# A change to a kernel

A Trainium2 kernel in raw Bass. Each change is traced through the code before it is run; then its result is given, and at the end why.

## The inputs

From the reference program:

~~~python
D_MODEL = 1024
BATCH = 1
SEQ = 512
DEPTH = 1
N_ATTN_HEADS = 8
ATTN_HEAD_DIM = 64
ATTN_WIDTH = N_ATTN_HEADS * ATTN_HEAD_DIM
MOBA_BLOCK = 256
MOBA_TOPK = 3
MOBA_QCHUNK = 64
ROPE_THETA = 10000.0
N_MLSTM_HEADS = 4
MLSTM_HEAD_DIM = 128
MLSTM_WIDTH = N_MLSTM_HEADS * MLSTM_HEAD_DIM
MLSTM_CHUNK = 64
MLSTM_CONV = 4
D_FF = 2816
FFN_CONV = 3
D_IN = 3 * ATTN_WIDTH + 4 * MLSTM_WIDTH + 2 * N_MLSTM_HEADS + 2 * D_MODEL
EPS = 1e-6
NEG = -1e30
kernel_name = "hybrid_moba_mlstm_convglu_block"
_drawn_inputs = setup_inputs
def setup_inputs(seed: int = 0) -> dict:
    key = jax.random.key(seed)
    ks = jax.random.split(key, 16)
    def nrm(k, shape, scale):
        return jax.random.normal(k, shape, jnp.float32) * scale
    x = nrm(ks[0], (BATCH, SEQ, D_MODEL), 1.0)
    positions = jnp.broadcast_to(jnp.arange(SEQ, dtype=jnp.int32), (BATCH, SEQ))
    return {
        "x": x,
        "positions": positions,
        "norm_mix_g": 1.0 + nrm(ks[1], (DEPTH, D_MODEL), 0.02),
        "w_in": nrm(ks[2], (DEPTH, D_MODEL, D_IN), D_MODEL ** -0.5),
        "conv_mlstm": nrm(ks[3], (DEPTH, MLSTM_CONV, 2 * MLSTM_WIDTH), MLSTM_CONV ** -0.5),
        "i_bias": nrm(ks[4], (DEPTH, N_MLSTM_HEADS), 0.1),
        "f_bias": 3.0 + nrm(ks[5], (DEPTH, N_MLSTM_HEADS), 0.5),
        "mlstm_norm_g": 1.0 + nrm(ks[6], (DEPTH, MLSTM_WIDTH), 0.02),
        "w_branch_attn": nrm(ks[7], (DEPTH, ATTN_WIDTH, D_MODEL), ATTN_WIDTH ** -0.5),
        "w_branch_mlstm": nrm(ks[8], (DEPTH, MLSTM_WIDTH, D_MODEL), MLSTM_WIDTH ** -0.5),
        "w_out": nrm(ks[9], (DEPTH, D_MODEL, D_MODEL), D_MODEL ** -0.5),
        "norm_ffn_g": 1.0 + nrm(ks[10], (DEPTH, D_MODEL), 0.02),
        "w_up": nrm(ks[11], (DEPTH, D_MODEL, 2 * D_FF), D_MODEL ** -0.5),
        "conv_ffn": nrm(ks[12], (DEPTH, FFN_CONV, 2 * D_FF), FFN_CONV ** -0.5),
        "w_down": nrm(ks[13], (DEPTH, D_FF, D_MODEL), D_FF ** -0.5),
        "norm_final_g": 1.0 + nrm(ks[14], (D_MODEL,), 0.02),
    }
def setup_inputs(seed=0):
    import zlib
    import numpy as np
    out = dict(_drawn_inputs(seed))
    spreads = {}
    factors = {'norm_mix_g': 4.526,
     'i_bias': 8.0,
     'mlstm_norm_g': 8.0,
     'norm_ffn_g': 4.043,
     'norm_final_g': 2.876}
    for name, (base, spread) in spreads.items():
        noise = np.random.default_rng([zlib.crc32(name.encode()), seed]).standard_normal(out[name].shape)
        drawn = base * np.exp(spread * noise) if base else spread * noise
        out[name] = __import__('jax').numpy.asarray(drawn.astype(out[name].dtype))
    for name, factor in factors.items():
        out[name] = (out[name] * factor).astype(out[name].dtype)
    return out
~~~

## The kernel

This version passes the check below. Parts that the changes do not touch are left out, as marked.

~~~python
from contextlib import ExitStack
import numpy as np
import concourse.bass as bass
from concourse import mybir
P = 128
F32 = mybir.dt.float32
F32R = mybir.dt.float32r
BF16 = mybir.dt.bfloat16
I32 = mybir.dt.int32
ALU = mybir.AluOpType
ACT = mybir.ActivationFunctionType
AX_X = mybir.AxisListType.X
SEQ, D = 512, 1024
NT = SEQ // P
KT = D // P
AH, AD = 8, 64
MH, MD = 4, 128
BW = 512
FF = 2816
NF = FF // P
GROUP = (12, 10)
EPS = 1e-6
NEG = -1e30
COL_IF = 7 * BW
COL_GA = COL_IF + 2 * MH
COL_GM = COL_GA + D
LOAD = 2048
TWO_PI = 6.283185307179586
ROUND = 1.5 * 2.0 ** 23
U_QA, U_KA, U_VA, U_QM, U_KM, U_VM, U_OM, U_GA0, U_GM0, U_GA1, U_B0, U_GM1, U_B1, U_O0, U_O1 = range(15)
N_UP = (2 * (U_O1 + 1), 2 * (U_O1 + 1) + GROUP[0] + GROUP[0] // 2)
N_DOWN = (N_UP[0] + GROUP[0], N_UP[1] + GROUP[1])
# ... lines 33 to 36 left out
def split_12bit(value, parts):
    out = []
    for _ in range(parts):
        e = int(np.floor(np.log2(abs(value)))) - 11
        q = round(value / 2.0 ** e) * 2.0 ** e
        out.append(q)
        value -= q
    return out
# ... lines 45 to 103 left out
        first = g * GROUP[0]
# ... lines 105 to 111 left out
def build(nc, x, positions, norm_mix_g, w_in, conv_mlstm, i_bias, f_bias, mlstm_norm_g, w_branch_attn,
# ... lines 113 to 116 left out
    w_in2 = w_in[0].rearrange("(k p) c -> p k c", p=P)
# ... lines 118 to 123 left out
    with ctx:
        base = [-(-nc.sbuf_base // 64) * 64]
        ctx.enter_context(nc.sbuf_tensor("arena", [P, (nc.sbuf_usable_end - base[0] - 64) // 4], F32))
# ... lines 127 to 131 left out
        def place(name, shape, dt, at):
            return nc.alloc_sbuf_tensor_at(name, shape, dt, offset=at)
        raw = place("w_raw", [P, 2, LOAD], F32, region(16384))
        w_hi = place("w_hi", [P, 4, LOAD], F32R, region(32768))
        w_lo = place("w_lo", [P, 4, LOAD], F32R, region(32768))
        at_h = region(32768)
        hT_hi = place("hT_hi", [P, KT, SEQ], F32R, at_h)
        hT_lo = place("hT_lo", [P, KT, SEQ], F32R, at_h + 16384)
# ... lines 140 to 142 left out
        x_sb = place("x_sb", [P, NT, D], F32, at_x)
# ... lines 144 to 150 left out
        at_a = region(16384)
        qT = place("qT", [P, 4, SEQ], F32, at_a)
        kT = place("kT", [P, 4, SEQ], F32, at_a + 8192)
        hmT_hi = place("hmT_hi", [P, 4, SEQ], F32R, at_a)
# ... lines 155 to 161 stand in the diff
        at_c = region(16384)
        rp = place("rp", [P, 2, 2, BW], F32, at_c)
        qr = place("qr", [P, 2, BW], F32, at_c + 8192)
        cosT = place("cosT", [P, NT, 32], F32, at_c + 12288)
# ... lines 166 to 171 left out
        trig = place("trig", [P, 8, P], F32, at_d)
# ... lines 173 to 176 left out
        wif_hi = place("wif_hi", [P, KT, P], F32R, at_e)
        wif_lo = place("wif_lo", [P, KT, P], F32R, at_e + 4096)
# ... lines 179 to 182 left out
        act_hi = place("act_hi", [P, GROUP[0], SEQ], F32R, at_b)
        act_lo = place("act_lo", [P, GROUP[0], SEQ], F32R, at_b + GROUP[0] * SEQ * 4)
# ... lines 185 to 193 left out
        ident = small("ident", [P, P], F32)
# ... lines 195 to 202 left out
        par_b = small("par_b", [P, 88], F32)
        wif_raw = small("wif_raw", [P, KT, 8], F32)
        stg_a = place("stg_a", [96, P], F32, at_d + 4096)
        stg_b = place("stg_b", [88, P], F32, at_d + 4608)
        pos_i = small("pos_i", [P, NT], I32)
        pos_f = small("pos_f", [P, NT], F32)
        invf = small("invf", [P, 32], F32)
        bias_if = small("bias_if", [36, 1], F32)
        ss = small("ss", [P, 16], F32)
        var = small("var", [P, 4], F32)
        seed_i = small("seed_i", [P, 4], I32)
        rstd = small("rstd", [P, 4], F32)
# ... lines 215 to 230 left out
        ps = ctx.enter_context(nc.psum_tensor("ps", [P, 8, 512], F32))
        def sem(name):
            return ctx.enter_context(nc.semaphore(name))
        bank_full = [sem(f"bank_full{b}") for b in range(8)]
        bank_free = [sem(f"bank_free{b}") for b in range(8)]
        raw_loaded = [sem(f"raw_loaded{i}") for i in range(2)]
        hi_ready, lo_ready = sem("hi_ready"), sem("lo_ready")
        x_loaded = [sem(f"x_loaded{t}") for t in range(NT)]
        x_again = sem("x_again")
        params_loaded, pos_loaded, wif_loaded = sem("params_loaded"), sem("pos_loaded"), sem("wif_loaded")
        gf_loaded, out_stored = sem("gf_loaded"), sem("out_stored")
# ... lines 242 to 248 stand in the diff
        max_ready, pv_done, tok_ready, at_hi_ready, atT_ready = (
            sem("max_ready"), sem("pv_done"), sem("tok_ready"), sem("at_hi_ready"), sem("atT_ready"))
        conv_tap, conv_tanh, conv_done = sem("conv_tap"), sem("conv_tanh"), sem("conv_done")
        ones_col = sem("ones_col")
        o_tanh, o_ready = sem("o_tanh"), sem("o_ready")
        em_ready, decay_ready, hm_raw, hm_sq, hm_ready = (
            sem("em_ready"), sem("decay_ready"), sem("hm_raw"), sem("hm_sq"), sem("hm_ready"))
        hm_hi_ready, hmT_ready = sem("hm_hi_ready"), sem("hmT_ready")
        m32_ready, mrg_hi_ready, mrg_ready = sem("m32_ready"), sem("mrg_hi_ready"), sem("mrg_ready")
        glu_tap, glu_silu, glu_prod, glu_hi, act_ready = (
            sem("glu_tap"), sem("glu_silu"), sem("glu_prod"), sem("glu_hi"), sem("act_ready"))
        down_used = sem("down_used")
        final_sq, out_ready = sem("final_sq"), sem("out_ready")
        dve_step, act_step, pool_step = sem("dve_step"), sem("act_step"), sem("pool_step")
        def wait_full(eng, tag):
            bank, _, full = plan[tag]
            eng.wait_ge(bank_full[bank], full)
# ... lines 266 to 268 left out
        def wait_bank(eng, tag):
            bank, k, _ = plan[tag]
            if k:
                eng.wait_ge(bank_free[bank], k)
        def B(tag):
            return ps[:, plan[tag][0], :]
        def fullsem(tag):
            return bank_full[plan[tag][0]]
        def freesem(tag):
            return bank_free[plan[tag][0]]
        class Steps:
# ... lines 280 to 285 left out
            def link(self, ins):
                self.eng.wait_ge(self.s, self.mark(ins))
        UNIT_LAST = {}
        for u in range(U_GA1 + 1):
            UNIT_LAST[u] = ("block", 4 * u + 3)
        UNIT_LAST[U_B0], UNIT_LAST[U_GM1], UNIT_LAST[U_B1] = ("y", 3, 1), ("gate", 3), ("y", 7, 1)
        UNIT_LAST[U_O0], UNIT_LAST[U_O1] = ("out", 3, 0), ("out", 3, 1)
        def wait_slot(eng, n):
# ... lines 294 to 299 stand in the diff
            for g in range(2):
                if N_UP[g] <= m < N_DOWN[g]:
                    wait_full(eng, ("up", g * GROUP[0] + m - N_UP[g], 1))
                    return
                last = N_DOWN[g] + GROUP[g] // 2 - 1
                if N_DOWN[g] <= m < last:
                    eng.wait_ge(down_used, (GROUP[0] // 2 - 1) * g + m - N_DOWN[g] + 1)
# ... lines 307 to 312 left out
        def _(sp):
            def load(n, parts, wait=True):
                if n >= 2 and wait:
                    sp.wait_ge(lo_ready, n - 1)
                for k, (src, shape) in enumerate(parts):
                    dst = raw[:, n % 2, k * 1024:(k + 1) * 1024].rearrange("p (k c) -> p k c", k=shape)
                    sp.dma_start(dst, src).then_inc(raw_loaded[n % 2], 16)
            def rect(w, k0, c0, cols):
                k = 1024 // cols
                return [(w[:, k0 + i * k:k0 + (i + 1) * k, c0:c0 + cols], k) for i in range(2)]
            def unit(u, w, c0):
                for half in range(2):
# ... lines 325 to 333 stand in the diff
            unit(U_GM0, w_in2, COL_GM)
            unit(U_GA1, w_in2, COL_GA + BW)
            load(2 * U_B0, rect(w_ba, 0, 0, BW))
            load(2 * U_B0 + 1, rect(w_bm, 0, 0, BW))
# ... lines 338 to 342 left out
            for g in range(2):
                with sp.Fori(0, GROUP[g] // 2) as it:
                    for j in range(2):
# ... lines 346 to 348 left out
                        for s in range(2):
                            dst = raw[:, n % 2, s * 1024:(s + 1) * 1024].rearrange("p (k c) -> p k c", k=KT)
                            sp.dma_start(dst, w_up2[:, :, bass.ds(col + s * FF, P)]).then_inc(raw_loaded[n % 2], 16)
# ... lines 352 to 354 left out
            for t in range(NT):
                sp.wait_ge(out_ready, t + 1)
                sp.dma_start(out_v[:, t, :], out_sb[:, t, :]).then_inc(out_stored, 16)
            sp.wait_ge(out_stored, 16 * NT)
# ... lines 359 to 369 stand in the diff
            steps.link(pool.tensor_copy(ident_b[:, :], ident[:, :]))
            steps.link(pool.affine_select(out=mask_ts[:, :], in_=mask_ts[:, :], compare_op=ALU.is_ge, fill=NEG,
                                          base=0, pattern=[[-1, P]], channel_multiplier=1))
# ... lines 373 to 378 stand in the diff
            pool.dma_start(x2[:, :, :], x_v).then_inc(x_again, 16)
            wait_full(pool, ("up", NF - 1, 1))
            pool.dma_start(gF[:, :], norm_final_g.partition_broadcast(P)).then_inc(gf_loaded, 16)
        @block.scalar
        def _(act):
# ... lines 384 to 399 stand in the diff
                act.activation(w_hi[:, n % 4, :], raw[:, n % 2, :], ACT.Copy).then_inc(hi_ready, 1)
            def norm_square(stage, t):
                if stage == 1:
                    act.wait_ge(x_loaded[t], 16)
                    src = x_sb
                else:
# ... lines 406 to 414 stand in the diff
                    wait_freed(act, (f"norm{stage}", t, j))
                    act.activation(hT_hi[:, 4 * j:4 * j + 4, t * P:(t + 1) * P], h32[:, t % 2, j, :, :],
# ... lines 417 to 428 stand in the diff
            act.wait_ge(wif_zeroed, 1)
            act.activation(wif_hi[:, :, 0:4], wif_raw[:, :, 0:4], ACT.Copy)
            act.activation(wif_hi[:, :, 32:36], wif_raw[:, :, 4:8], ACT.Copy).then_inc(wif_hi_ready, 1)
            act.wait_ge(angles_ready, 1)
            act.activation(cosT[:, :, :], trig[:, 1, :].rearrange("p (t c) -> p t c", t=NT), ACT.Sin, scale=TWO_PI)
            act.activation(sinT[:, :, 0, :], trig[:, 0, :].rearrange("p (t c) -> p t c", t=NT), ACT.Sin, scale=-TWO_PI)
            act.activation(sinT[:, :, 1, :], trig[:, 0, :].rearrange("p (t c) -> p t c", t=NT), ACT.Sin,
                           scale=TWO_PI).then_inc(trig_ready, 1)
# ... lines 437 to 552 left out
            def merge_hi(n):
                act.wait_ge(m32_ready, n + 1)
                dst = (mrg_hi0, mrg_hi1)[n // 4]
                act.activation(dst[:, n % 4, :], prob[:, n % 2, :], ACT.Copy, scale=0.5).then_inc(mrg_hi_ready, 1)
# ... lines 557 to 560 left out
            for m in range(4):
                wait_full(act, ("gate", m))
                if m == 0:
                    act.wait_ge(m32_ready, 4)
# ... lines 565 to 581 stand in the diff
            def glu(g, f, n, bank_at, it):
                f0 = g * GROUP[0]
                for s in range(2):
                    bank, _, full = plan[("up", f, s)]
                    act.wait_ge(bank_full[bank], 2 * it + full)
# ... lines 587 to 601 left out
            for g in range(2):
                f0, n0 = g * GROUP[0], N_UP[g]
                first = 0
                if g == 0:
                    for j in range(4):
                        glu(g, f0 + j, n0 + j, None, 0)
                    first = 4
                loops = (GROUP[g] - first) // 4
# ... lines 610 to 623 left out
        def _(dve):
            steps = Steps(dve, dve_step)
            link, mark = steps.link, steps.mark
            def split_lo(n):
                dve.wait_ge(hi_ready, n + 1)
                dve.tensor_tensor(w_lo[:, n % 4, :], raw[:, n % 2, :], w_hi[:, n % 4, :].bitcast(F32),
                                  ALU.subtract).then_inc(lo_ready, 1)
            def rsqrt(sums, count, cols):
                v, y, t = var[:, 0:cols], rstd[:, 0:cols], newt[:, 0:cols]
                link(dve.tensor_scalar(v, sums, 1.0 / count, EPS, ALU.mult, ALU.add))
                link(dve.tensor_scalar(seed_i[:, 0:cols], v.bitcast(I32), 1, None, ALU.logical_shift_right))
                link(dve.tensor_scalar(y.bitcast(I32), seed_i[:, 0:cols], -1.0, float(0x5F3759DF), ALU.mult, ALU.add))
                for _ in range(3):
# ... lines 637 to 654 stand in the diff
            def norm_lo(stage, t):
                for j in range(2):
                    dve.wait_ge(h_hi_ready, 8 * (stage - 1) + 2 * t + j + 1)
# ... lines 658 to 708 stand in the diff
                              ALU.subtract).then_inc(wif_ready, 1)
            split_lo(2)
            split_lo(3)
            dve.wait_ge(trig_ready, 1)
            def rope(c):
                t, tag, b = c % NT, ("block", c), c % 2
                wait_full(dve, tag)
                src = B(tag).rearrange("p (h s c) -> p h s c", h=AH, s=2)
# ... lines 717 to 721 left out
                for s in range(2):
                    sb = sinT[:, t, s, :].unsqueeze(1).to_broadcast([P, AH, 32])
                    ins = dve.tensor_tensor(m2[:, :, s, :], src[:, :, 1 - s, :], sb, ALU.mult)
# ... lines 725 to 773 left out
            def decay_mask(i):
# ... lines 775 to 780 left out
                ins = dve.tensor_tensor(em[:, 0, :].rearrange("p (h t) -> p h t", h=MH),
# ... lines 782 to 810 left out
            def mlstm_norm(i):
# ... lines 812 to 814 left out
                for h in range(MH):
                    sl = slice(h * P, (h + 1) * P)
                    ins = dve.scalar_tensor_tensor(em[:, 1, sl], em[:, 1, sl], rstd[:, h:h + 1], o_sig[:, i, sl],
# ... lines 818 to 829 left out
            for c in range(NBLK):
# ... lines 831 to 835 left out
                if 12 <= c < 20:
# ... lines 837 to 839 left out
                    for sh in (1, 2, 3):
                        ins = dve.scalar_tensor_tensor(a[:, sh:], B(tag)[:, 0:SEQ - sh], tap_m(3 - sh, m), a[:, sh:],
# ... lines 842 to 880 left out
            def merge(n):
                ga = (gate_a0, gate_a1)[n // 4][:, n % 4, :]
                if n == 0:
                    wait_freed(dve, ("block", 39))
                if n == 4:
                    wait_freed(dve, ("gate", 3))
                for s, gt in ((0, ga), (1, gate_m[:, n % 4, :])):
                    tag = ("y", n, s)
                    wait_full(dve, tag)
                    dst = (prob, probT)[s][:, n % 2, :]
                    dve.scalar_tensor_tensor(dst, gt, 1.0, B(tag), ALU.add, ALU.mult).then_inc(freesem(tag), 1)
                wait_freed(dve, ("y", n, 0))
                wait_freed(dve, ("y", n, 1))
                dve.tensor_tensor(prob[:, n % 2, :], prob[:, n % 2, :], probT[:, n % 2, :], ALU.add).then_inc(m32_ready, 1)
                dve.wait_ge(mrg_hi_ready, n + 1)
                hi, lo = ((mrg_hi0, mrg_lo0), (mrg_hi1, mrg_lo1))[n // 4]
                dve.scalar_tensor_tensor(lo[:, n % 4, :], prob[:, n % 2, :], 0.5, hi[:, n % 4, :].bitcast(F32),
                                         ALU.mult, ALU.subtract).then_inc(mrg_ready, 1)
            for n in range(4):
                merge(n)
            split_lo(2 * U_B0 + 4)
# ... lines 902 to 936 stand in the diff
            split_lo(2 * U_O1 + 5)
            def glu(g, f, n, it, step):
                f0 = g * GROUP[0]
                banks = [plan[("up", f, s)] for s in range(2)]
                for sh in (1, 2):
                    for s in range(2):
# ... lines 943 to 947 left out
                        ins = dve.scalar_tensor_tensor(a[:, sh:], ps[:, banks[s][0], 0:SEQ - sh],
# ... lines 949 to 959 left out
                sl = bass.ds(4 * it + (f - f0), 1)
                dve.tensor_tensor(act_lo[:, sl, :], sil[:, f % 2:f % 2 + 1, :], act_hi[:, sl, :].bitcast(F32),
                                  ALU.subtract).then_inc(act_ready, 1)
            for g in range(2):
                f0, n0 = g * GROUP[0], N_UP[g]
                first = 0
                if g == 0:
# ... lines 967 to 969 left out
                    first = 4
                loops = (GROUP[g] - first) // 4
                with dve.Fori(0, loops) as it:
                    for j in range(4):
                        glu(g, f0 + first + j, n0 + first + j, it, 8 * it + (steps.n + 2 * j))
                steps.n += 8 * loops
# ... lines 976 to 982 stand in the diff
                    for n in range(2):
                        tag = ("down", g, t, n)
                        wait_full(dve, tag)
                        sl = x2[:, t, n * 512:(n + 1) * 512]
                        if g == 1:
                            wait_freed(dve, ("down", 0, t, n))
                        else:
                            wait_freed(dve, ("out", t, n))
                        dve.tensor_tensor(sl, B(tag), sl, ALU.add).then_inc(freesem(tag), 1)
                    if g == 1:
                        dve.wait_ge(final_sq, t + 1)
                        rsqrt(ss[:, t:t + 1], D, 1)
                        if t == 0:
# ... lines 996 to 1001 stand in the diff
                pe.matmul(dst, l_hi, r_hi, start=start, stop=False)
                pe.matmul(dst, l_hi, r_lo, start=False, stop=False)
                return pe.matmul(dst, l_lo, r_hi, start=False, stop=stop)
            def wslice(n, cols):
                k = LOAD // cols
                return [w[:, n % 4, :].rearrange("p (k c) -> p k c", k=k) for w in (w_hi, w_lo)]
            def token_block(tag, u, t, src=None):
                wait_bank(pe, tag)
                for k in range(KT):
# ... lines 1011 to 1016 stand in the diff
                        lh, ll = hT_hi[:, k, sl], hT_lo[:, k, sl]
                    else:
                        lh, ll = src(k, t)
                    ins = mm3(B(tag), lh, ll, wh[:, k % 4, :], wl[:, k % 4, :], k == 0, k == KT - 1)
                ins.then_inc(fullsem(tag), 1)
            def feature_block(tag, u, m):
                wait_bank(pe, tag)
                for k in range(KT):
                    n = 2 * u + k // 4
                    if k % 4 == 0:
                        pe.wait_ge(lo_ready, n + 1)
                    wh, wl = wslice(n, 512)
                    sl = slice(m * P, (m + 1) * P)
                    ins = mm3(B(tag), wh[:, k % 4, sl], wl[:, k % 4, sl], hT_hi[:, k, :], hT_lo[:, k, :],
# ... lines 1031 to 1043 stand in the diff
            pe.transpose(ps[:, 6, 0:96], stg_a[:, :], ident[0:96, 0:96])
            pe.transpose(ps[:, 6, 96:184], stg_b[:, :], ident[0:88, 0:88]).then_inc(stage_T, 1)
            norm_T(1, 0)
            pe.wait_ge(consts, 2)
            def score(g):
                i, hp = g // 4, g % 4
                n = (i + 1) * P
# ... lines 1051 to 1122 left out
            def m_T(i):
# ... lines 1124 to 1126 left out
                for k in range(4):
                    ins = pe.transpose(B(tag)[:, k * P:(k + 1) * P], em[:, 1, k * P:(k + 1) * P], ident[:, :])
                ins.then_inc(fullsem(tag), 1)
            for c in range(NBLK):
# ... lines 1131 to 1140 stand in the diff
                    token_block(tag, u, m)
                if 1 <= c <= 8:
                    rt = ("rope", c - 1)
                    wait_bank(pe, rt)
                    if c == 1:
                        pe.wait_ge(params_ready, 2)
                    pe.wait_ge(rope_done, c)
                    for k in range(4):
                        ins = pe.transpose(B(rt)[:, k * P:(k + 1) * P], qr[:, (c - 1) % 2, k * P:(k + 1) * P], ident[:, :])
                    ins.then_inc(fullsem(rt), 1)
# ... lines 1151 to 1185 left out
            def branches(u, n):
                m = n % 4
                for s, (src_hi, src_lo) in enumerate(((atT_hi, atT_lo), (hmT_hi, hmT_lo))):
# ... lines 1189 to 1196 left out
                    wh, wl = wslice(2 * u + s, 512)
                    sl = slice(m * P, (m + 1) * P)
                    for k in range(4):
                        ins = mm3(B(tag), wh[:, k, sl], wl[:, k, sl], src_hi[:, k, :], src_lo[:, k, :], k == 0, k == 3)
                    ins.then_inc(fullsem(tag), 1)
# ... lines 1202 to 1204 left out
                feature_block(("gate", m), U_GM1, m)
            for n in range(4, 8):
                branches(U_B1, n)
            def merged(k, t):
# ... lines 1209 to 1222 stand in the diff
                    bank, k0, _ = plan[("up", f, s)]
                    pe.wait_ge(bank_free[bank], 2 * it + k0)
                    wh, wl = [w[:, n % 4, s * 1024:(s + 1) * 1024].rearrange("p (k c) -> p k c", k=KT) for w in (w_hi, w_lo)]
                    for k in range(KT):
# ... lines 1227 to 1261 stand in the diff
    import numpy as _np
    import concourse.bacc as _bacc
    from concourse import mybir as _mybir
    from concourse.bass_utils import run_bass_kernel_spmd as _run
# ... lines 1266 to 1273 left out
    args.append(nc.dram_tensor("inv_freq", freq.shape, _mybir.dt.float32, kind="ExternalInput").ap())
# ... lines 1275 to 1278 left out
~~~

## The check

Each version is built for the chip and then run in the instruction-level simulator with its race detector on. The run must end, and the outputs must be finite and agree with the reference within bounds. A version can fail by a data race, a semaphore race, a deadlock, NaN or inf, wrong values, a read of memory that it has not written, or a refusal by the build. The simulator fills memory that was never written with NaN and refuses most reads of bytes that still belong to an earlier tile.

## Change 1, to the kernel above

~~~diff
--- before.py
+++ after.py
@@ -155,7 +155,8 @@
         hmT_lo = place("hmT_lo", [P, 4, SEQ], F32R, at_a + 8192)
         x2 = place("x2", [P, NT, D], F32, at_a)
         at_b = region(16384)
-        xs = place("xs", [P, 2, D], F32, at_b)
+        sq = place("sq", [P, D], F32, at_b)
+        diag = place("diag", [P, NT, P], F32, at_b + 4096)
         h32 = place("h32", [P, 2, 2, 4, P], F32, at_b + 8192)
         atT_hi = place("atT_hi", [P, 4, SEQ], F32R, at_b)
         atT_lo = place("atT_lo", [P, 4, SEQ], F32R, at_b + 8192)
@@ -242,7 +243,7 @@
         consts = sem("consts")
         wif_zeroed, wif_hi_ready, wif_ready = sem("wif_zeroed"), sem("wif_hi_ready"), sem("wif_ready")
         stage_T, params_ready = sem("stage_T"), sem("params_ready")
-        sumsq_ready, xs_ready, h_hi_ready, hT_ready = sem("sumsq_ready"), sem("xs_ready"), sem("h_hi_ready"), sem("hT_ready")
+        sumsq_ready, diag_ready, h_hi_ready, hT_ready = sem("sumsq_ready"), sem("diag_ready"), sem("h_hi_ready"), sem("hT_ready")
         angles_ready, trig_ready = sem("angles_ready"), sem("trig_ready")
         rope_done = sem("rope_done")
         f_row, f_abs, f_ln, rows_ready, expm_ready = sem("f_row"), sem("f_abs"), sem("f_ln"), sem("rows_ready"), sem("expm_ready")
@@ -294,6 +295,9 @@
             m = n - 4
             if m < 0:
                 return
+            if m in (2 * U_B0, 2 * U_B1):
+                wait_full(eng, ("y", 3 if m == 2 * U_B0 else 7, 0))
+                return
             if m < N_UP[0]:
                 wait_full(eng, UNIT_LAST[m // 2])
                 return
@@ -325,9 +329,10 @@
                     load(2 * u + half, rect(w, 4 * half, c0, BW))
             sp.dma_start(x_sb[:, 0, :], x_v[:, 0, :]).then_inc(x_loaded[0], 16)
             load(0, rect(w_in2, 0, 0, BW))
-            load(1, rect(w_in2, 4, 0, BW))
             for t in range(1, NT):
                 sp.dma_start(x_sb[:, t, :], x_v[:, t, :]).then_inc(x_loaded[t], 16)
+                if t == 1:
+                    load(1, rect(w_in2, 4, 0, BW))
             for u in range(U_KA, U_OM + 1):
                 unit(u, w_in2, u * BW)
             unit(U_GA0, w_in2, COL_GA)
@@ -359,11 +364,21 @@
         @block.gpsimd
         def _(pool):
             steps = Steps(pool, pool_step)
-            pool.memset(wif_hi[:, :, :].bitcast(F32), 0.0)
-            pool.memset(wif_lo[:, :, :].bitcast(F32), 0.0).then_inc(wif_zeroed, 1)
             steps.link(pool.memset(ident[:, :], 0.0))
             pool.affine_select(out=ident[:, :], in_=ident[:, :], compare_op=ALU.not_equal, fill=1.0, base=0,
                                pattern=[[-1, P]], channel_multiplier=1).then_inc(consts, 1)
+            pool.dma_start(stg_a[16:48, :], conv_mlstm[0].rearrange("j (c p) -> (j c) p", p=P)).then_inc(params_loaded, 16)
+            pool.dma_start(stg_a[48:52, :], mlstm_norm_g[0].rearrange("(k p) -> k p", p=P)).then_inc(params_loaded, 16)
+            pool.dma_start(stg_a[52:96, :], conv_ffn[0, 2].rearrange("(c p) -> c p", p=P)).then_inc(params_loaded, 16)
+            pool.dma_start(stg_b[:, :], conv_ffn[0, 0:2].rearrange("j (c p) -> (j c) p", p=P)).then_inc(params_loaded, 16)
+            pool.dma_start(pos_i[:, :], positions.rearrange("o (t p) -> p (o t)", p=P),
+                           allow_slow_non_contiguous=True).then_inc(pos_loaded, 16)
+            pool.dma_start(invf[:, :], inv_freq[0].partition_broadcast(P)).then_inc(pos_loaded, 16)
+            pool.dma_start(bias_if[0:4, :], i_bias.rearrange("o h -> h o")).then_inc(pos_loaded, 16)
+            pool.dma_start(bias_if[32:36, :], f_bias.rearrange("o h -> h o")).then_inc(pos_loaded, 16)
+            pool.dma_start(wif_raw[:, :, :], w_in2[:, :, COL_IF:COL_IF + 8]).then_inc(wif_loaded, 16)
+            pool.memset(wif_hi[:, :, :].bitcast(F32), 0.0)
+            pool.memset(wif_lo[:, :, :].bitcast(F32), 0.0).then_inc(wif_zeroed, 1)
             pool.memset(mask_ts[:, :], 0.0)
             pool.memset(mask_st[:, :], 0.0)
             pool.wait_ge(consts, 1)
@@ -373,6 +388,34 @@
             steps.link(pool.affine_select(out=mask_st[:, :], in_=mask_st[:, :], compare_op=ALU.is_ge, fill=NEG,
                                           base=0, pattern=[[1, P]], channel_multiplier=-1))
             pool.memset(ones_r[:, :], 1.0).then_inc(consts, 1)
+            ang, a_hi, a_lo, acc, t0, t1 = (trig[:, s, :] for s in (2, 3, 4, 0, 5, 6))
+            pool.wait_ge(pos_loaded, 64)
+            steps.link(pool.tensor_copy(pos_f[:, :], pos_i[:, :]))
+            steps.link(pool.tensor_tensor(ang.rearrange("p (t c) -> p t c", t=NT),
+                                   pos_f[:, :].unsqueeze(2).to_broadcast([P, NT, 32]),
+                                   invf[:, :].unsqueeze(1).to_broadcast([P, NT, 32]), ALU.mult))
+            steps.link(pool.scalar_tensor_tensor(t0, ang, 4097.0, ang, ALU.mult, ALU.subtract))
+            steps.link(pool.scalar_tensor_tensor(a_hi, ang, 4097.0, t0, ALU.mult, ALU.subtract))
+            steps.link(pool.tensor_tensor(a_lo, ang, a_hi, ALU.subtract))
+            c1, c2, c3, c4 = split_12bit(1.0 / TWO_PI, 4)
+            steps.link(pool.tensor_scalar(acc, a_hi, c4, None, ALU.mult))
+            steps.link(pool.scalar_tensor_tensor(acc, a_lo, c3, acc, ALU.mult, ALU.add))
+            steps.link(pool.scalar_tensor_tensor(acc, a_hi, c3, acc, ALU.mult, ALU.add))
+            steps.link(pool.scalar_tensor_tensor(acc, a_lo, c2, acc, ALU.mult, ALU.add))
+            for part, c in ((a_lo, c1), (a_hi, c2), (a_hi, c1)):
+                steps.link(pool.tensor_scalar(t0, part, c, None, ALU.mult))
+                steps.link(pool.tensor_scalar(t1, t0, ROUND, -ROUND, ALU.add, ALU.add))
+                steps.link(pool.tensor_tensor(t0, t0, t1, ALU.subtract))
+                steps.link(pool.tensor_tensor(acc, acc, t0, ALU.add))
+            for dst, shift in ((trig[:, 1, :], 0.25), (acc, 0.0)):
+                steps.link(pool.tensor_scalar(t0, acc, shift, None, ALU.add))
+                steps.link(pool.tensor_scalar(t1, t0, ROUND, -ROUND, ALU.add, ALU.add))
+                steps.link(pool.tensor_tensor(t0, t0, t1, ALU.subtract))
+                ins = pool.tensor_scalar(dst, t0, -0.4999999, 0.4999999, ALU.max, ALU.min)
+                if shift:
+                    steps.link(ins)
+                else:
+                    ins.then_inc(angles_ready, 1)
             pool.wait_ge(conv_done, 8)
             pool.memset(vm[:, :, :, MD:MD + 1], 1.0).then_inc(ones_col, 1)
             wait_full(pool, ("y", 7, 1))
@@ -384,16 +427,6 @@
             steps = Steps(act, act_step)
             act.dma_start(stg_a[0:8, :], norm_mix_g[0].rearrange("(k p) -> k p", p=P)).then_inc(params_loaded, 16)
             act.dma_start(stg_a[8:16, :], norm_ffn_g[0].rearrange("(k p) -> k p", p=P)).then_inc(params_loaded, 16)
-            act.dma_start(stg_a[16:48, :], conv_mlstm[0].rearrange("j (c p) -> (j c) p", p=P)).then_inc(params_loaded, 16)
-            act.dma_start(stg_a[48:52, :], mlstm_norm_g[0].rearrange("(k p) -> k p", p=P)).then_inc(params_loaded, 16)
-            act.dma_start(stg_a[52:96, :], conv_ffn[0, 2].rearrange("(c p) -> c p", p=P)).then_inc(params_loaded, 16)
-            act.dma_start(stg_b[:, :], conv_ffn[0, 0:2].rearrange("j (c p) -> (j c) p", p=P)).then_inc(params_loaded, 16)
-            act.dma_start(pos_i[:, :], positions.rearrange("o (t p) -> p (o t)", p=P),
-                          allow_slow_non_contiguous=True).then_inc(pos_loaded, 16)
-            act.dma_start(invf[:, :], inv_freq[0].partition_broadcast(P)).then_inc(pos_loaded, 16)
-            act.dma_start(bias_if[0:4, :], i_bias.rearrange("o h -> h o")).then_inc(pos_loaded, 16)
-            act.dma_start(bias_if[32:36, :], f_bias.rearrange("o h -> h o")).then_inc(pos_loaded, 16)
-            act.dma_start(wif_raw[:, :, :], w_in2[:, :, COL_IF:COL_IF + 8]).then_inc(wif_loaded, 16)
             def split_hi(n):
                 act.wait_ge(raw_loaded[n % 2], 32 * (n // 2 + 1))
                 wait_slot(act, n)
@@ -406,9 +439,9 @@
                     wait_freed(act, ("out", t, 0))
                     wait_freed(act, ("out", t, 1))
                     src = x2
-                if t >= 2:
-                    wait_full(act, (f"norm{stage}", t - 2, 1))
-                act.activation(xs[:, t % 2, :], src[:, t, :], ACT.Square,
+                if t or stage == 2:
+                    act.wait_ge(sumsq_ready, 4 * (stage - 1) + t)
+                act.activation(sq[:, :], src[:, t, :], ACT.Square,
                                accum_out=ss[:, t:t + 1]).then_inc(sumsq_ready, 1)
             def norm_hi(stage, t):
                 for j in range(2):
@@ -417,12 +450,12 @@
                                    ACT.Copy).then_inc(h_hi_ready, 1)
             norm_square(1, 0)
             split_hi(0)
+            norm_square(1, 1)
             norm_hi(1, 0)
+            norm_square(1, 2)
+            norm_square(1, 3)
             split_hi(1)
-            norm_square(1, 1)
-            norm_square(1, 2)
             norm_hi(1, 1)
-            norm_square(1, 3)
             norm_hi(1, 2)
             norm_hi(1, 3)
             act.wait_ge(wif_loaded, 16)
@@ -565,17 +598,17 @@
                 act.activation(gate_m[:, m, :], B(("gate", m)), ACT.Tanh, scale=0.5).then_inc(freesem(("gate", m)), 1)
             split_hi(2 * U_GM1 + 4)
             split_hi(2 * U_GM1 + 5)
-            for n in range(4, 8):
-                if n == 7:
-                    split_hi(2 * U_B1 + 4)
-                    split_hi(2 * U_B1 + 5)
+            for n in range(4, 7):
                 merge_hi(n)
+            split_hi(2 * U_B1 + 4)
+            merge_hi(7)
+            split_hi(2 * U_B1 + 5)
             for t in range(NT - 1):
                 norm_square(2, t)
                 norm_hi(2, t)
             split_hi(2 * U_O0 + 4)
+            norm_square(2, 3)
             split_hi(2 * U_O0 + 5)
-            norm_square(2, 3)
             norm_hi(2, 3)
             split_hi(2 * U_O1 + 4)
             split_hi(2 * U_O1 + 5)
@@ -637,18 +670,19 @@
                     link(dve.scalar_tensor_tensor(t, y, -0.5, y, ALU.mult, ALU.mult))
                     link(dve.tensor_tensor(t, t, v, ALU.mult))
                     link(dve.scalar_tensor_tensor(y, t, 1.5, y, ALU.add, ALU.mult))
-            def norm_scale(stage, t):
-                src = x_sb if stage == 1 else x2
-                dve.wait_ge(sumsq_ready, 4 * (stage - 1) + t + 1)
-                rsqrt(ss[:, t:t + 1], D, 1)
-                dve.tensor_scalar(xs[:, t % 2, :], src[:, t, :], rstd[:, 0:1], None, ALU.mult).then_inc(xs_ready, 1)
+            def norm_diag(stage, first, count):
+                dve.wait_ge(sumsq_ready, 4 * (stage - 1) + first + count)
+                rsqrt(ss[:, first:first + count], D, count)
+                for i in range(count):
+                    dve.tensor_scalar(diag[:, first + i, :], ident[:, :], rstd[:, i:i + 1], None,
+                                      ALU.mult).then_inc(diag_ready, 1)
             def norm_gain(stage, t):
                 gT = g1T if stage == 1 else g2T
                 for j in range(2):
                     tag = (f"norm{stage}", t, j)
                     wait_full(dve, tag)
                     if stage == 1 and t == 0 and j == 0:
-                        dve.wait_ge(params_ready, 2)
+                        dve.wait_ge(params_ready, 1)
                     dve.tensor_tensor(h32[:, t % 2, j, :, :], B(tag).rearrange("p (k t) -> p k t", k=4),
                                       gT[:, 4 * j:4 * j + 4].unsqueeze(2).to_broadcast([P, 4, P]),
                                       ALU.mult).then_inc(freesem(tag), 1)
@@ -658,51 +692,22 @@
                     sl = slice(t * P, (t + 1) * P)
                     dve.tensor_tensor(hT_lo[:, 4 * j:4 * j + 4, sl], h32[:, t % 2, j, :, :],
                                       hT_hi[:, 4 * j:4 * j + 4, sl].bitcast(F32), ALU.subtract).then_inc(hT_ready, 1)
+            dve.wait_ge(consts, 1)
+            norm_diag(1, 0, 1)
             dve.wait_ge(stage_T, 1)
             dve.tensor_copy(par_a[:, :], ps[:, 6, 0:96]).then_inc(params_ready, 1)
-            dve.tensor_copy(par_b[:, :], ps[:, 6, 96:184]).then_inc(params_ready, 1)
-            norm_scale(1, 0)
             norm_gain(1, 0)
             split_lo(0)
             norm_lo(1, 0)
-            norm_scale(1, 1)
+            norm_diag(1, 1, 3)
             split_lo(1)
             norm_gain(1, 1)
-            norm_scale(1, 2)
             norm_lo(1, 1)
             norm_gain(1, 2)
-            norm_scale(1, 3)
             norm_lo(1, 2)
+            dve.tensor_copy(par_b[:, :], ps[:, 6, 96:184]).then_inc(params_ready, 1)
             norm_gain(1, 3)
             norm_lo(1, 3)
-            ang, a_hi, a_lo, acc, t0, t1 = (trig[:, s, :] for s in (2, 3, 4, 0, 5, 6))
-            dve.wait_ge(pos_loaded, 64)
-            link(dve.tensor_copy(pos_f[:, :], pos_i[:, :]))
-            link(dve.tensor_tensor(ang.rearrange("p (t c) -> p t c", t=NT),
-                                   pos_f[:, :].unsqueeze(2).to_broadcast([P, NT, 32]),
-                                   invf[:, :].unsqueeze(1).to_broadcast([P, NT, 32]), ALU.mult))
-            link(dve.scalar_tensor_tensor(t0, ang, 4097.0, ang, ALU.mult, ALU.subtract))
-            link(dve.scalar_tensor_tensor(a_hi, ang, 4097.0, t0, ALU.mult, ALU.subtract))
-            link(dve.tensor_tensor(a_lo, ang, a_hi, ALU.subtract))
-            c1, c2, c3, c4 = split_12bit(1.0 / TWO_PI, 4)
-            link(dve.tensor_scalar(acc, a_hi, c4, None, ALU.mult))
-            link(dve.scalar_tensor_tensor(acc, a_lo, c3, acc, ALU.mult, ALU.add))
-            link(dve.scalar_tensor_tensor(acc, a_hi, c3, acc, ALU.mult, ALU.add))
-            link(dve.scalar_tensor_tensor(acc, a_lo, c2, acc, ALU.mult, ALU.add))
-            for part, c in ((a_lo, c1), (a_hi, c2), (a_hi, c1)):
-                link(dve.tensor_scalar(t0, part, c, None, ALU.mult))
-                link(dve.tensor_scalar(t1, t0, ROUND, -ROUND, ALU.add, ALU.add))
-                link(dve.tensor_tensor(t0, t0, t1, ALU.subtract))
-                link(dve.tensor_tensor(acc, acc, t0, ALU.add))
-            for dst, shift in ((trig[:, 1, :], 0.25), (acc, 0.0)):
-                link(dve.tensor_scalar(t0, acc, shift, None, ALU.add))
-                link(dve.tensor_scalar(t1, t0, ROUND, -ROUND, ALU.add, ALU.add))
-                link(dve.tensor_tensor(t0, t0, t1, ALU.subtract))
-                ins = dve.tensor_scalar(dst, t0, -0.4999999, 0.4999999, ALU.max, ALU.min)
-                if shift:
-                    link(ins)
-                else:
-                    ins.then_inc(angles_ready, 1)
             dve.wait_ge(wif_hi_ready, 1)
             dve.tensor_tensor(wif_lo[:, :, 0:4], wif_raw[:, :, 0:4], wif_hi[:, :, 0:4].bitcast(F32), ALU.subtract)
             dve.tensor_tensor(wif_lo[:, :, 32:36], wif_raw[:, :, 4:8], wif_hi[:, :, 32:36].bitcast(F32),
@@ -902,35 +907,29 @@
             split_lo(2 * U_B0 + 5)
             split_lo(2 * U_GM1 + 4)
             split_lo(2 * U_GM1 + 5)
-            for n in range(4, 8):
-                if n == 7:
-                    split_lo(2 * U_B1 + 4)
-                    split_lo(2 * U_B1 + 5)
+            for n in range(4, 7):
                 merge(n)
-            def residual(t):
-                if t == 0:
+            split_lo(2 * U_B1 + 4)
+            merge(7)
+            split_lo(2 * U_B1 + 5)
+            def residual(t, n):
+                if t == 0 and n == 0:
                     dve.wait_ge(x_again, 16)
-                for n in range(2):
-                    tag = ("out", t, n)
-                    wait_full(dve, tag)
-                    sl = x2[:, t, n * 512:(n + 1) * 512]
-                    dve.tensor_tensor(sl, B(tag), sl, ALU.add).then_inc(freesem(tag), 1)
-            residual(0)
-            norm_scale(2, 0)
-            norm_gain(2, 0)
-            norm_lo(2, 0)
-            residual(1)
-            norm_scale(2, 1)
-            norm_gain(2, 1)
-            norm_lo(2, 1)
-            residual(2)
-            norm_scale(2, 2)
-            norm_gain(2, 2)
-            norm_lo(2, 2)
+                tag = ("out", t, n)
+                wait_full(dve, tag)
+                sl = x2[:, t, n * 512:(n + 1) * 512]
+                dve.tensor_tensor(sl, B(tag), sl, ALU.add).then_inc(freesem(tag), 1)
+            for t in range(NT - 1):
+                residual(t, 0)
+                residual(t, 1)
+                norm_diag(2, t, 1)
+                norm_gain(2, t)
+                norm_lo(2, t)
+            residual(3, 0)
             split_lo(2 * U_O0 + 4)
+            residual(3, 1)
+            norm_diag(2, 3, 1)
             split_lo(2 * U_O0 + 5)
-            residual(3)
-            norm_scale(2, 3)
             norm_gain(2, 3)
             norm_lo(2, 3)
             split_lo(2 * U_O1 + 4)
@@ -976,7 +975,7 @@
                 for j in range(first + 4 * loops, GROUP[g]):
                     glu(g, f0 + j, n0 + j, 0, steps.n)
                     steps.n += 2
-                for d in range(GROUP[g] // 2):
+                for d in range(GROUP[g] // 2 - 1):
                     if N_DOWN[g] + d + 4 < N_LOADS:
                         split_lo(N_DOWN[g] + d + 4)
                 for t in range(NT):
@@ -996,6 +995,8 @@
                             dve.wait_ge(gf_loaded, 16)
                         dve.scalar_tensor_tensor(out_sb[:, t, :], x2[:, t, :], rstd[:, 0:1], gF[:, :], ALU.mult,
                                                  ALU.mult).then_inc(out_ready, 1)
+                if g == 0:
+                    split_lo(N_DOWN[0] + GROUP[0] // 2 + 3)
         @block.tensor
         def _(pe):
             def mm3(dst, l_hi, l_lo, r_hi, r_lo, start, stop):
@@ -1011,6 +1012,10 @@
                     n = 2 * u + k // 4
                     if k % 4 == 0:
                         pe.wait_ge(lo_ready, n + 1)
+                        if u == U_QA:
+                            pe.wait_ge(hT_ready, 2 * t + k // 4 + 1)
+                    elif u == U_O0 and t == 0:
+                        pe.wait_ge(mrg_ready, k + 1)
                     wh, wl = wslice(n, 512)
                     if src is None:
                         sl = slice(t * P, (t + 1) * P)
@@ -1031,13 +1036,14 @@
                               k == 0, k == KT - 1)
                 ins.then_inc(fullsem(tag), 1)
             def norm_T(stage, t):
-                pe.wait_ge(xs_ready, 4 * (stage - 1) + t + 1)
+                src = x_sb if stage == 1 else x2
+                pe.wait_ge(diag_ready, 4 * (stage - 1) + t + 1)
                 for j in range(2):
                     tag = (f"norm{stage}", t, j)
                     wait_bank(pe, tag)
                     for k in range(4):
-                        ins = pe.transpose(B(tag)[:, k * P:(k + 1) * P], xs[:, t % 2, (4 * j + k) * P:(4 * j + k + 1) * P],
-                                           ident[:, :])
+                        ins = pe.matmul(B(tag)[:, k * P:(k + 1) * P], src[:, t, (4 * j + k) * P:(4 * j + k + 1) * P],
+                                        diag[:, t, :], start=True, stop=True)
                     ins.then_inc(fullsem(tag), 1)
             pe.wait_ge(consts, 1)
             pe.wait_ge(params_loaded, 96)
@@ -1131,10 +1137,10 @@
                 u, m = c // 4, c % 4
                 tag = ("block", c)
                 if c < 2:
-                    for t in ((1, 2), (3,))[c]:
+                    for t in ((), (1, 2))[c]:
                         norm_T(1, t)
-                if c < NT:
-                    pe.wait_ge(hT_ready, 2 * (c + 1))
+                if c == 2:
+                    norm_T(1, 3)
                 if u in (U_QM, U_KM, U_GA0, U_GM0, U_GA1):
                     feature_block(tag, u, m)
                 else:
@@ -1209,14 +1215,12 @@
                 hi, lo = ((mrg_hi0, mrg_lo0), (mrg_hi1, mrg_lo1))[k // 4]
                 sl = slice(t * P, (t + 1) * P)
                 return hi[:, k % 4, sl], lo[:, k % 4, sl]
-            pe.wait_ge(mrg_ready, 8)
+            pe.wait_ge(mrg_ready, 5)
             for t in range(NT):
                 for n in range(2):
                     token_block(("out", t, n), U_O0 + n, t, merged)
                     if n == 0 and t >= 1:
                         norm_T(2, t - 1)
-            norm_T(2, NT - 1)
-            pe.wait_ge(hT_ready, 16)
             def up(f, n, it):
                 pe.wait_ge(lo_ready, 4 * it + (n + 1))
                 for s in range(2):
@@ -1227,35 +1231,68 @@
                         ins = mm3(ps[:, bank, :], wh[:, k, :], wl[:, k, :], hT_hi[:, k, :], hT_lo[:, k, :],
                                   k == 0, k == KT - 1)
                     ins.then_inc(bank_full[bank], 1)
+            def up_first():
+                n = N_UP[0]
+                pe.wait_ge(lo_ready, n + 1)
+                for part in range(2):
+                    cols = (slice(0, 3 * P), slice(3 * P, SEQ))[part]
+                    if part == 0:
+                        pe.wait_ge(hT_ready, 14)
+                    else:
+                        pe.wait_ge(hT_ready, 16)
+                    for s in range(2):
+                        tag = ("up", 0, s)
+                        if part == 0:
+                            wait_bank(pe, tag)
+                        wh, wl = [w[:, n % 4, s * 1024:(s + 1) * 1024].rearrange("p (k c) -> p k c", k=KT) for w in (w_hi, w_lo)]
+                        for k in range(KT):
+                            ins = mm3(B(tag)[:, cols], wh[:, k, :], wl[:, k, :], hT_hi[:, k, cols], hT_lo[:, k, cols],
+                                      k == 0, k == KT - 1)
+                            if part == 0 and s == 0 and k == KT - 1:
+                                norm_T(2, NT - 1)
+                        if part == 1:
+                            ins.then_inc(fullsem(tag), 1)
+            up_first()
             for g in range(2):
                 f0, n0 = g * GROUP[0], N_UP[g]
-                loops = GROUP[g] // 4
+                first = 0
+                if g == 0:
+                    for j in range(1, 4):
+                        up(f0 + j, n0 + j, 0)
+                    first = 4
+                loops = (GROUP[g] - first) // 4
                 with pe.Fori(0, loops) as it:
                     for j in range(4):
-                        up(f0 + j, n0 + j, it)
-                for j in range(4 * loops, GROUP[g]):
+                        up(f0 + first + j, n0 + first + j, it)
+                for j in range(first + 4 * loops, GROUP[g]):
                     up(f0 + j, n0 + j, 0)
                 nd = GROUP[g] // 2
-                for d in range(nd):
-                    n = N_DOWN[g] + d
-                    pe.wait_ge(lo_ready, n + 1)
+                def down(d, t, c):
+                    tag, n = ("down", g, t, c), N_DOWN[g] + d
+                    if d == 0:
+                        wait_bank(pe, tag)
+                    wh, wl = wslice(n, 1024)
+                    sl, cs = slice(t * P, (t + 1) * P), slice(c * 512, (c + 1) * 512)
+                    for k in range(2):
+                        ins = mm3(B(tag), act_hi[:, 2 * d + k, sl], act_lo[:, 2 * d + k, sl], wh[:, k, cs], wl[:, k, cs],
+                                  d == 0 and k == 0, d == nd - 1 and k == 1)
+                    if d == nd - 1:
+                        ins.then_inc(fullsem(tag), 1)
+                    return ins
+                together = nd - 1 if g == 0 else nd - 2
+                for d in range(together):
+                    pe.wait_ge(lo_ready, N_DOWN[g] + d + 1)
                     pe.wait_ge(act_ready, f0 + 2 * d + 2)
-                    wh, wl = wslice(n, 1024)
-                    order = (2, 3, 0, 1) if d == 0 else range(NT)
-                    for t in order:
+                    for t in (2, 3, 0, 1) if d == 0 else range(NT):
                         for c in range(2):
-                            tag = ("down", g, t, c)
-                            if d == 0:
-                                wait_bank(pe, tag)
-                            for k in range(2):
-                                sl = slice(t * P, (t + 1) * P)
-                                cs = slice(c * 512, (c + 1) * 512)
-                                ins = mm3(B(tag), act_hi[:, 2 * d + k, sl], act_lo[:, 2 * d + k, sl],
-                                          wh[:, k, cs], wl[:, k, cs], d == 0 and k == 0, d == nd - 1 and k == 1)
-                            if d == nd - 1:
-                                ins.then_inc(fullsem(tag), 1)
-                    if d < nd - 1:
-                        ins.then_inc(down_used, 1)
+                            ins = down(d, t, c)
+                    ins.then_inc(down_used, 1)
+                pe.wait_ge(lo_ready, N_DOWN[g] + nd)
+                pe.wait_ge(act_ready, f0 + 2 * nd)
+                for t in range(NT):
+                    for c in range(2):
+                        for d in range(together, nd):
+                            down(d, t, c)
 _INS = ["x", "positions", "norm_mix_g", "w_in", "conv_mlstm", "i_bias", "f_bias", "mlstm_norm_g", "w_branch_attn",
         "w_branch_mlstm", "w_out", "norm_ffn_g", "w_up", "conv_ffn", "w_down", "norm_final_g"]
 def kernel(**inputs):
~~~

### Trace

1. The hunks in order.
- Placement: `xs` becomes `sq` [P, D] at at_b and `diag` [P, NT, P] at at_b+4096.
- Semaphores: `xs_ready` becomes `diag_ready`.
- `wait_slot`: the `w_hi`/`w_lo` slots of loads m = 2*U_B0 and 2*U_B1 are released by ("y", 3, 0) and ("y", 7, 0).
- SP: load(1) moves to after the x tile 1 load.
- Pool: takes nine parameter DMAs, and the angle arithmetic on `trig`.
- ACT: loses those DMAs; `norm_square` writes `sq` and waits `sumsq_ready`; the order of squares and splits changes.
- DVE: `norm_scale` becomes `norm_diag`; the `par_b` copy moves later; the angle block leaves; residual, split and merge order changes.
- PE: `norm_T` becomes a matmul by `diag`; the stage 1 `hT_ready` waits and part of the `mrg_ready` wait move into `token_block`; stage 1 norms move in the block loop; `up_first` and `down` are new.

2. Space and overlay. `sq` takes 1024*4 = 4096 bytes and `diag` 4*128*4 = 2048, ending at at_b+6144, below `h32` at at_b+8192. Could `act_hi`, at at_b with 2048 bytes a slot, overwrite `diag` while it is read? Slot 2 covers 4096..6144. A glu for up block 2 needs that block's full count, and PE issues norm_T(2, 3) inside `up_first`, earlier. The Trainium skill's PSUM page says matmuls start and complete in program order, so the reads are over. Closed.

3. `sq` rewritten by ACT. `act.wait_ge(sumsq_ready, 4 * (stage - 1) + t)`: stage 1, t = 1 waits 1; t = 3 waits 3; stage 2, t = 0 waits 4, t = 3 waits 7. Each is the count after the previous square, and only ACT raises it. Stage 2 squares also follow the "out" frees, so PE's `atT_hi` reads in `branches` are past. No overlap is left.

4. DMA counts. `params_loaded`: two on ACT and four on Pool give 96, the total, matching `pe.wait_ge(params_loaded, 96)`. `pos_loaded`: four on Pool, 64, and `pool.wait_ge(pos_loaded, 64)` is the total. The moved block took DVE's `pos_loaded` wait with it; ordering reaches ACT by `angles_ready` and DVE by `trig_ready`, so later uses of `bias_if` still follow. Pool operands are all in SBUF, and its dependent steps are linked one by one. Closed.

5. `norm_diag` operands. It reads `ident` after `dve.wait_ge(consts, 1)`, raised by the Pool affine_select that finishes `ident`. `rstd` is written by the linked last Newton step. First call: sumsq_ready 1, one column; second: waits 0+1+3 = 4, three columns, giving diag_ready 1 then 4. PE reads `x_sb` or `x2` behind `diag_ready`; that follows the square, which waited for the load or the residual. The product with a diagonal scales and transposes as before. Sound.

6. The stage 1 order on PE is next. Before the loop: stage transposes, norm_T(1, 0). In the loop:

`for t in ((), (1, 2))[c]:` gives nothing at c = 0 and tiles 1 and 2 at c = 1; `if c == 2: norm_T(1, 3)` gives tile 3 at c = 2.

At c = 0, `token_block` waits hT_ready 1 and 2, from norm_lo(1, 0). Lo splits 0 and 1 are needed. DVE issues norm_gain(1, 0), split_lo(0), norm_lo(1, 0), norm_diag(1, 1, 3), split_lo(1), none of which needs a later PE norm. ACT issues norm_hi(1, 0), squares 2 and 3, then split_hi(1), so hi_ready 2 arrives. Block 0 runs.

7. At c = 1, norm_T(1, 1) and norm_T(1, 2) need diag_ready 2 and 3, which norm_diag(1, 1, 3) supplies. Block 1 waits hT_ready 3 and 4 from norm_lo(1, 1). Supplied the bank waits are met, it runs. In the same trip, still before c = 2:

`if 1 <= c <= 8:` ... `if c == 1: pe.wait_ge(params_ready, 2)` then `pe.wait_ge(rope_done, c)` with c = 1.

params_ready 2 comes from the `par_b` copy, placed after norm_lo(1, 2) and before norm_gain(1, 3), so it arrives. Does rope_done 1 arrive as well?

8. DVE after the `par_b` copy: `norm_gain(1, 3)`, `norm_lo(1, 3)`, the wif subtractions, split_lo(2), split_lo(3), `dve.wait_ge(trig_ready, 1)`, and only then `def rope(c)`. `rope` cannot be called before its definition, so rope(0) is behind norm_gain(1, 3) in DVE's stream. The line that raises `rope_done` is left out, but PE transposes `qr[:, (c - 1) % 2, ...]`, the rope result, behind that wait.

norm_gain(1, 3) begins with `wait_full(dve, ("norm1", 3, 0))`. That count is raised by PE's norm_T(1, 3), which now stands at the top of trip c = 2, after the rope wait of trip c = 1. PE waits for rope(0); DVE, before rope(0), waits for norm_T(1, 3). This is a cycle.

9. Can another increment open it? The plan lines are left out. Should an earlier use of that bank meet the count, it would have to be a norm, block 0, block 1 or the rope transpose that is itself stuck. In the old version the PE order was tiles 1 and 2, block 0, tile 3, block 1, rope 0, so tile 3 was issued before block 1 and before the rope wait. The plan is untouched, and a later tag in that order on the same bank carries a larger count and waits for the norm's frees, which would block PE sooner. Neither case lets DVE through.

10. ACT and Pool give no help. ACT's norm_hi(1, 3) follows DVE's norm_gain(1, 3) output, and the `trig` work there stands behind it. Pool's later `conv_done` wait is further on. SP stops on `lo_ready`. All streams halt.

11. The late places, briefly. `up_first` waits hT_ready 14 for columns 0..383, then norm_T(2, 3), then 16; DVE's norm_diag(2, 3) does not need it first. The final U_O0 waits `mrg_ready` 5 then k+1 up to 8. In `down`, `together` is 5 for g = 0 and 3 for g = 1; down_used rises 5 times in group 0, matching `(GROUP[0] // 2 - 1) * g`. None of these is reached.

12. Weighing. The cycle of steps 7 and 8 depends on program order only: PE's trip 1 holds for rope_done 1, and DVE cannot reach rope(0) without the tile 3 norm that PE issues in trip 2. It is met on every schedule, early in the run, before any output. A deadlock is forecast.

Verdict before the run: it deadlocks (chance of passing: 4 in 100).

### Result

The version was refused by the build.

~~~text
ValueError: I-375: Engine Pool is invalid for TensorScalarPtr instruction. Must be DVE. A scalar_tensor_tensor runs only on the Vector engine (DVE), and the compiler refuses the program. Use nc.vector.scalar_tensor_tensor
  line 1313, in kernel: build(nc, *args)
  line 364, in build: @block.gpsimd
  line 397, in _: steps.link(pool.scalar_tensor_tensor(t0, ang, 4097.0, ang, ALU.mult, ALU.subtract))
~~~

## Trying a fix

The build refuses the first `pool.scalar_tensor_tensor` of the moved angle block: that instruction runs only on the Vector engine. The change moved the arithmetic from `dve` to `pool` with the calls unchanged. The message names one line, but four more carry the slip: the `a_hi` line and three `acc` lines. Step 4 checked memory and links, not the instruction. Each needs a Pool multiply and a linked `tensor_tensor`. `t1` can hold 4097 * `ang`, and `t0` each product, as both are free there; this keeps the work on Pool. The refusal also hides the cycle of steps 7 and 8: norm_T(1, 3) in trip 2 stands behind the `rope_done` wait of trip 1. Issuing it before block 1 breaks that cycle and keeps block 0 early.

~~~diff
--- before.py
+++ after.py
@@ -395,12 +395,13 @@
                                    pos_f[:, :].unsqueeze(2).to_broadcast([P, NT, 32]),
                                    invf[:, :].unsqueeze(1).to_broadcast([P, NT, 32]), ALU.mult))
-            steps.link(pool.scalar_tensor_tensor(t0, ang, 4097.0, ang, ALU.mult, ALU.subtract))
-            steps.link(pool.scalar_tensor_tensor(a_hi, ang, 4097.0, t0, ALU.mult, ALU.subtract))
+            steps.link(pool.tensor_scalar(t1, ang, 4097.0, None, ALU.mult))
+            steps.link(pool.tensor_tensor(t0, t1, ang, ALU.subtract))
+            steps.link(pool.tensor_tensor(a_hi, t1, t0, ALU.subtract))
             steps.link(pool.tensor_tensor(a_lo, ang, a_hi, ALU.subtract))
             c1, c2, c3, c4 = split_12bit(1.0 / TWO_PI, 4)
             steps.link(pool.tensor_scalar(acc, a_hi, c4, None, ALU.mult))
-            steps.link(pool.scalar_tensor_tensor(acc, a_lo, c3, acc, ALU.mult, ALU.add))
-            steps.link(pool.scalar_tensor_tensor(acc, a_hi, c3, acc, ALU.mult, ALU.add))
-            steps.link(pool.scalar_tensor_tensor(acc, a_lo, c2, acc, ALU.mult, ALU.add))
+            for part, c in ((a_lo, c3), (a_hi, c3), (a_lo, c2)):
+                steps.link(pool.tensor_scalar(t0, part, c, None, ALU.mult))
+                steps.link(pool.tensor_tensor(acc, acc, t0, ALU.add))
             for part, c in ((a_lo, c1), (a_hi, c2), (a_hi, c1)):
                 steps.link(pool.tensor_scalar(t0, part, c, None, ALU.mult))
@@ -1138,8 +1139,6 @@
                 tag = ("block", c)
                 if c < 2:
-                    for t in ((), (1, 2))[c]:
+                    for t in ((), (1, 2, 3))[c]:
                         norm_T(1, t)
-                if c == 2:
-                    norm_T(1, 3)
                 if u in (U_QM, U_KM, U_GA0, U_GM0, U_GA1):
                     feature_block(tag, u, m)
~~~

Pool keeps only copies, `tensor_tensor` and `tensor_scalar`, with the same products and sums in the same order and every step linked. Tile 3 now precedes block 1, so norm_gain(1, 3) and then rope(0) can run; its diagonal comes with diag_ready 4, and no DVE work it needs waits for block 1. The remaining risk is the left-out bank plan: block 0 still precedes norms 1 and 2, and `up_first` precedes norm_T(2, 3). Shared banks there would deadlock. Chance of passing: 77 in 100.

The patched version stopped with an error in the simulator.

~~~text
RuntimeError: Attempt to update semaphore #125 params_loaded in software dma but it must start at 0 and instead its value is 16
~~~

### A second try, on top of the first

The first fault is gone: the build accepted the Pool arithmetic and the run began. Another fault that it hid now shows. A software DMA, the kind issued from Pool, was to update `params_loaded` while that already stood at 16; its semaphore must be 0 at its first use. The change splits six transfers: ACT keeps two, for `stg_a[0:8]` and `stg_a[8:16]`, and Pool takes four, all on `params_loaded`. One ACT completion gives 16 before Pool's first transfer, which follows the two linked `ident` steps. Step 4 added 96 without regard to the queue kind. `pos_loaded` and `wif_loaded` are raised by Pool alone in the printed code. Pool's four need their own semaphore, counted to 64, beside ACT's 32; both queues then keep the transfers the change gave them.

~~~diff
--- before.py
+++ after.py
@@ -241,4 +241,5 @@
         params_loaded, pos_loaded, wif_loaded = sem("params_loaded"), sem("pos_loaded"), sem("wif_loaded")
         gf_loaded, out_stored = sem("gf_loaded"), sem("out_stored")
+        pool_params = sem("pool_params")
         consts = sem("consts")
         wif_zeroed, wif_hi_ready, wif_ready = sem("wif_zeroed"), sem("wif_hi_ready"), sem("wif_ready")
@@ -368,8 +369,8 @@
             pool.affine_select(out=ident[:, :], in_=ident[:, :], compare_op=ALU.not_equal, fill=1.0, base=0,
                                pattern=[[-1, P]], channel_multiplier=1).then_inc(consts, 1)
-            pool.dma_start(stg_a[16:48, :], conv_mlstm[0].rearrange("j (c p) -> (j c) p", p=P)).then_inc(params_loaded, 16)
-            pool.dma_start(stg_a[48:52, :], mlstm_norm_g[0].rearrange("(k p) -> k p", p=P)).then_inc(params_loaded, 16)
-            pool.dma_start(stg_a[52:96, :], conv_ffn[0, 2].rearrange("(c p) -> c p", p=P)).then_inc(params_loaded, 16)
-            pool.dma_start(stg_b[:, :], conv_ffn[0, 0:2].rearrange("j (c p) -> (j c) p", p=P)).then_inc(params_loaded, 16)
+            pool.dma_start(stg_a[16:48, :], conv_mlstm[0].rearrange("j (c p) -> (j c) p", p=P)).then_inc(pool_params, 16)
+            pool.dma_start(stg_a[48:52, :], mlstm_norm_g[0].rearrange("(k p) -> k p", p=P)).then_inc(pool_params, 16)
+            pool.dma_start(stg_a[52:96, :], conv_ffn[0, 2].rearrange("(c p) -> c p", p=P)).then_inc(pool_params, 16)
+            pool.dma_start(stg_b[:, :], conv_ffn[0, 0:2].rearrange("j (c p) -> (j c) p", p=P)).then_inc(pool_params, 16)
             pool.dma_start(pos_i[:, :], positions.rearrange("o (t p) -> p (o t)", p=P),
                            allow_slow_non_contiguous=True).then_inc(pos_loaded, 16)
@@ -1048,5 +1049,6 @@
                     ins.then_inc(fullsem(tag), 1)
             pe.wait_ge(consts, 1)
-            pe.wait_ge(params_loaded, 96)
+            pe.wait_ge(params_loaded, 32)
+            pe.wait_ge(pool_params, 64)
             pe.transpose(ps[:, 6, 0:96], stg_a[:, :], ident[0:96, 0:96])
             pe.transpose(ps[:, 6, 96:184], stg_b[:, :], ident[0:88, 0:88]).then_inc(stage_T, 1)
~~~

`pool_params` is raised only by Pool, so it is 0 at its first software DMA. PE waits for 32 and 64, each the full total of its queue, so the stage transposes still follow all six transfers. No other printed line waits on `params_loaded`; a left-out one that wanted 96 would hang. One more semaphore is added to the kernel's total. The bank order of block 0 and `up_first` is still untested, which is the main remaining doubt. Chance of passing: 77 in 100.

The patched version passed the check.

The passing run confirms the unfused Pool arithmetic and the separate `pool_params`; it was not run on a chip. The patch cures both faults. Tile 3's norm gives up its place after block 1, and no run tested that move alone. Three corrections: only the `ident` memset is linked, since the affine_select ends in `.then_inc(consts, 1)`; not every step of the angle block is linked, since the last one ends in `.then_inc(angles_ready, 1)`; and `norm_T(2, NT - 1)` stands inside `up_first`, not after it.

## Why change 1 failed

The rule that decides the build comes from the message: a `scalar_tensor_tensor` belongs to the Vector engine. Before the change the same calls stood in the `dve` stream, which made them legal.

The second rule is on the Trainium skill's DMA page: a semaphore is dedicated to its DMAs and must be 0 at their first use. In the kernel before the change ACT issued all six `params_loaded` transfers, so no software DMA met a count that another queue had raised.

On a chip. The build refuses this version, so no program exists and nothing reaches a chip.

The trace in hindsight. Step 4 went wrong twice. It closed the moved block with "Pool operands are all in SBUF, and its dependent steps are linked one by one", which tests memory and order but not whether Pool may execute each instruction. Listing the method names of the moved block would have raised the question. It also accepted `params_loaded` because two on ACT and four on Pool give 96: the total is right, but the two kinds of queue share one semaphore.

Step 12 then forecast the deadlock as the result, although a build refusal comes before any run.

The cycle of steps 7 and 8 is consistent with the printed order and likely real, but no run showed it. The patched version does not have it: `for t in ((), (1, 2, 3))[c]:` issues tile 3 before block 1, and so before the rope wait.

To carry over. When a block of instructions is moved from the Vector engine to Pool, check each method name for legality on the new engine, not only its operands' memory and its semaphores; `scalar_tensor_tensor` is refused there. When DMAs are moved to Pool, check also that their semaphore is still 0 at the first of them, so that no other queue can have raised it by then: a right total is not enough.
